# A change to a kernel

A Trainium2 kernel in raw Bass. Each change is traced through the code before it is run; then its result is given, and at the end why.

## The inputs

From the reference program:

~~~python
D_MODEL = 1024
BATCH = 1
SEQ = 1024
DEPTH = 2
N_META = 16
HEAD_DIM = 64
N_HEADS = D_MODEL // HEAD_DIM
N_A_LAYERS = DEPTH // 2
N_B_LAYERS = DEPTH - N_A_LAYERS
DECAY_LORA = 64
ICLR_LORA = 64
VRES_LORA = 32
Q_BLOCK = 128
NORM_EPS = 1e-6
GN_EPS = 64e-5
A_IN_WIDTH = 4 * D_MODEL + DECAY_LORA + ICLR_LORA
kernel_name = "yoco_rwkv7_fox_hybrid"
_drawn_inputs = setup_inputs
def setup_inputs(seed: int = 0) -> dict:
    key = jax.random.key(seed)
    ks = iter(jax.random.split(key, 40))
    D, H, NA, NB = D_MODEL, N_HEADS, N_A_LAYERS, N_B_LAYERS
    def nrm(shape, scale):
        return scale * jax.random.normal(next(ks), shape, jnp.float32)
    def unif(shape):
        return jax.random.uniform(next(ks), shape, jnp.float32, 0.05, 0.95)
    return {
        "x": nrm((BATCH, SEQ, D), 1.0),
        "meta_tokens": nrm((N_META, D), 1.0),
        "a_norm": 1.0 + nrm((NA, D), 0.1),
        "a_w_in": nrm((NA, D, A_IN_WIDTH), D ** -0.5),
        "a_shift_mu": unif((NA, A_IN_WIDTH)),
        "a_vres_down": nrm((NA - 1, D, VRES_LORA), D ** -0.5),
        "a_vres_mu": unif((NA - 1, VRES_LORA)),
        "a_vres_up": nrm((NA - 1, VRES_LORA, D), VRES_LORA ** -0.5),
        "a_vres_bias": 0.5 + nrm((NA - 1, D), 0.1),
        "a_decay_up": nrm((NA, DECAY_LORA, D), 0.5 * DECAY_LORA ** -0.5),
        "a_decay_bias": -0.5 + nrm((NA, D), 0.5),
        "a_iclr_up": nrm((NA, ICLR_LORA, D), ICLR_LORA ** -0.5),
        "a_iclr_bias": nrm((NA, D), 0.1),
        "a_k_k": 0.85 + nrm((NA, D), 0.05),
        "a_k_a": 1.0 + nrm((NA, D), 0.05),
        "a_r_k": nrm((NA, D), 0.1),
        "a_gn_w": 1.0 + nrm((NA, D), 0.1),
        "a_gn_b": nrm((NA, D), 0.02),
        "a_w_out": nrm((NA, D, D), 0.5 * D ** -0.5),
        "kv_norm": 1.0 + nrm((D,), 0.1),
        "kv_w": nrm((D, 2 * D + H), D ** -0.5),
        "kv_f_bias": 3.0 + nrm((H,), 0.5),
        "k_norm": 1.0 + nrm((HEAD_DIM,), 0.1),
        "b_norm": 1.0 + nrm((NB, D), 0.1),
        "b_w_in": nrm((NB, D, 2 * D), D ** -0.5),
        "b_q_norm": 1.0 + nrm((NB, HEAD_DIM), 0.1),
        "b_w_out": nrm((NB, D, D), 0.5 * D ** -0.5),
    }
def setup_inputs(seed=0):
    import zlib
    import numpy as np
    out = dict(_drawn_inputs(seed))
    spreads = {}
    factors = {'meta_tokens': 3.75,
     'a_decay_up': 3.6,
     'a_iclr_bias': 5.31,
     'a_k_k': 8.0,
     'a_k_a': 4.152,
     'a_gn_b': 8.0,
     'kv_norm': 4.775,
     'kv_f_bias': 2.835,
     'k_norm': 8.0,
     'b_norm': 4.862,
     'b_q_norm': 7.581}
    for name, (base, spread) in spreads.items():
        noise = np.random.default_rng([zlib.crc32(name.encode()), seed]).standard_normal(out[name].shape)
        drawn = base * np.exp(spread * noise) if base else spread * noise
        out[name] = __import__('jax').numpy.asarray(drawn.astype(out[name].dtype))
    for name, factor in factors.items():
        out[name] = (out[name] * factor).astype(out[name].dtype)
    return out
~~~

## The kernel

This version passes the check below. Parts that the changes do not touch are left out, as marked.

~~~python
from contextlib import ExitStack
import numpy as np
import concourse.bass as bass
from concourse import mybir
F32 = mybir.dt.float32
F32R = mybir.dt.float32r
BF16 = mybir.dt.bfloat16
ALU = mybir.AluOpType
ACT = mybir.ActivationFunctionType
AX = mybir.AxisListType
P = 128
D = 1024
SEQ = 1024
META = 16
T = SEQ + META
HD = 64
H = D // HD
KO = D // P
SEG = 348
TP = 3 * SEG
# ... lines 21 to 35 left out
NQ = 18
# ... lines 37 to 43 left out
param_tr param_copied param_derived pads_zero setup_dve setup_pool
x_tr x_evac xt_stored h_sq h_sumsq h_ln h_rstd xn_mul x_hi x_lo
mu_done carried shifted lora_tanh pair_params gn_params up_copied dec_done icl_done dec_tanh icl_tanh
logw cumlog iclr cum_before exp_in exp_neg exp_before chunk_end kk_raw kk_sq kk_sumsq kk_guard kk_ln kk_rn
kk_norm a_tilde r_tilde k_mix k_new k_tilde kk_a b_tilde bonus_prod bonus_sum bonus z_tanh z_gate state_zero
# ... lines 49 to 55 stand in the diff
h_loaded0 h_loaded1 fin_sum fin_tr fin_evac fin_stored0 fin_stored1
""".split()
class Signals:
    pass
def build(nc, x, meta, rows, w_in, up, w_out, kv_w, f_bias, b_w_in, b_w_out, ident_d, masks_d, levels_d,
          causal_d, out):
    ctx = ExitStack()
    with ctx:
        def sb(name, shape, dt=F32):
            return ctx.enter_context(nc.sbuf_tensor(name, shape, dt))
        S = Signals()
        for name in NAMES:
# ... lines 68 to 73 stand in the diff
        ob_scr = nc.dram_tensor("ob_scr", (KO, P, SEQ), F32, kind="Internal").ap()
        c_scr = nc.dram_tensor("c_scr", (H, 2, TP), F32, kind="Internal").ap()
# ... lines 76 to 78 left out
        all_ones = sb("all_ones", [P, P])
# ... lines 80 to 88 left out
        xh = sb("xh", [P, KO, TP], F32R)
        xl = sb("xl", [P, KO, TP], F32R)
        wr = sb("wr", [P, 2, KO, P])
        wh = sb("wh", [P, 4, KO, P], F32R)
# ... lines 93 to 106 left out
        ps = ctx.enter_context(nc.psum_tensor("ps", [P, 8, 512], F32))
        at = [0]
# ... lines 109 to 112 left out
        def carve_b(n):
            at[0] += n
            assert at[0] <= ARENA_B, at[0]
            return arena_b[:, at[0] - n:at[0]]
        h_t = carve(KO * TP).rearrange("p (k t) -> p k t", k=KO)
        sq2 = [carve(TP), carve(TP)]
        rstd = carve(TP)
# ... lines 120 to 122 left out
        at[0] = 0
        SEG_T = [(0, META + 2 * P)] + [(META + i * P, META + (i + 2) * P) for i in (2, 4, 6)]
        NSEG, SW = len(SEG_T), META + 2 * P
        reset = [carve(SW), carve(2 * P)]
        ar = carve(2 * NT * P).rearrange("p (a t) -> p a t", a=2)
        b_t, k_t, v_t = carve(3 * P), carve(3 * P), carve(3 * P)
# ... lines 129 to 134 stand in the diff
        tiles_at = at[0]
        rows_sb = [carve(4 * P).rearrange("p (a t) -> p a t", a=4) for _ in range(5)]
# ... lines 137 to 139 left out
        wu = [carve(2 * P).rearrange("p (a t) -> p a t", a=2) for _ in range(5)]
        qs = [carve(P) for _ in range(2)]
# ... lines 142 to 148 stand in the diff
        vflat = [carve_b(NT * P).rearrange("p (t x) -> p t x", t=NT) for _ in range(2)]
        pt = [carve_b(512) for _ in range(3)]
        dln = carve_b(512)
        ob = carve_b(SEQ)
# ... lines 153 to 161 stand in the diff
            return a.rearrange("p (c t) -> p c t", c=3)
        def param(c, n=1):
# ... lines 164 to 166 left out
        def f32(a):
            return a.bitcast(F32)
        TILE_TOK = [META] + [P] * KO
        TILE_AT = [0] + [META + P * i for i in range(KO)]
        N_A = 1
        N_AO = N_A + 4 * KO
        N_F = N_AO + KO
        N_B = N_F + 1
        N_BO = N_B + 4 * KO
        A_ORDER = [Q_MUK, Q_MUV, Q_MUR, Q_MUZ]
        UNITS = [(qb_, kt) for qb_ in range(2) for kt in range(4 * qb_ + 5)]
        NU = len(UNITS)
# ... lines 179 to 188 left out
        NCH = 22
        B_G, B_SM, B_ST, B_PV = (0, 1), (2, 3), (4, 5), (6, 7)
        def chunk(p, local):
            return NCH * p + NCH - 2 + local
        def order(e, more):
            at_ = [[] for _ in range(NU)]
# ... lines 195 to 200 left out
            if more and e == 1:
                for i in range(3):
                    at_[i] += [("proj", 2, i)]
                    at_[5 + i] += [("proj", 3, i)]
                at_[4] += [("vrow", 0, i) for i in range(2)]
# ... lines 206 to 211 stand in the diff
                at_[12] += [("maxrow", 1 - e)]
            steps = [("scores", e, 0), ("scores", e, 1)]
            if e == 0 or more:
                steps = [("stack", 1 - e)] + steps
# ... lines 216 to 230 left out
        B_US, B_Y, B_P, B_X, B_GA = 0, 1, (2, 3), (4, 5), (6, 7)
# ... lines 232 to 239 left out
        def local_cols(u):
            s_ = 0 if u < 3 else (u - 1) // 2
            c0 = (u - TILES_IN[s_][0] + (1 if s_ else 0)) * P
# ... lines 243 to 250 stand in the diff
        def round_order(s_, chain, front, weights):
            body, places = [], 0
            for g in ROUNDS[s_]:
                for kind in ([("rows", g), None, ("amat", g), None]
                             + sum(([("p", g, l), None, ("x", g, l), None] for l in range(LEVELS[g])), [])
                             + [("q", g), None, ("w", g), None]):
                    body.append(kind)
                    places += kind is None
            fill = [[] for _ in range(places)]
            start = places - 16
            if chain:
                prev = TILES_IN[s_ - 1]
                slots = [("chain", u, i) for u in prev for i in range(5)]
                for i, c in enumerate(slots):
                    fill[i * (9 if s_ else 12) // len(slots)].append(c)
            if front:
                at_ = AT_LATER
                if s_ == 0:
                    at_ = AT_FIRST
                for a, c in zip(at_, FRONT):
                    fill[start + a].append(c)
                if weights and s_ == 3:
                    fill[0] = [("scale", 2), ("scale", 3)] + fill[0]
                    fill[5] += [("split", 2)]
                    fill[8] += [("split", 3)]
                if weights and s_ == 1:
                    fill[3] += [("scale", 0), ("scale", 1)]
                if weights and s_ == 2:
                    fill[7] += [("split", 0)]
                    fill[10] += [("split", 1)]
            if chain:
                fill[places - 7].append(("gn1",))
                fill[places - 5].append(("gn2",))
                fill[places - 3].append(("gn3",))
            steps, i = [], 0
            for b in body:
                if b is None:
                    steps += fill[i]
                    i += 1
# ... lines 290 to 295 stand in the diff
        @block.sync
        def _(sp_):
            sync = sp_
            for dst, src in ((ident[:, :], ident_d), (masks[:, :], masks_d), (levels[:, :], levels_d),
                             (causal_f, causal_d), (fb_in[0:H, :], f_bias)):
                sync.dma_start(dst, src).then_inc(S.consts_loaded, 16)
# ... lines 302 to 307 left out
            def load_w(n, src, slot, wait):
                if wait is not None:
                    sync.wait_ge(S.w_lo, wait)
                    if not isinstance(wait, int):
                        sync.sem_inc(S.w_asked, 1)
                sync.dma_start(wr[:, slot, :, 0:src.shape[2]], src).then_inc(W_LOADED[slot], 16)
# ... lines 314 to 318 left out
            sync.wait_ge(S.x_lo, KO)
            sync.dma_start(upall, up).then_inc(S.up_loaded, 16)
            with sync.Fori(0, KO) as p:
                cols = [sync.snap(p * P + base) for base in (D, 2 * D, 0, 3 * D)]
# ... lines 323 to 342 stand in the diff
                for j, (w, col) in enumerate(((kvw, cols[0]), (bw, cols[0]), (kvw, cols[1]), (bw, cols[1]))):
                    load_w(None, w[:, :, bass.ds(col, P)], (N_B + j) % 2, 4 * p + N_B + j)
# ... lines 345 to 352 stand in the diff
            out_v = out.rearrange("(t p) c -> p t c", p=P)
            def load_h(m):
                if m >= 2:
                    sync.wait_ge(S.fin_sum, m - 1)
                sync.dma_start(hres[m % 2], xt_scr[:, m * TP + META:m * TP + T]).then_inc(H_LOADED[m % 2], 16)
# ... lines 358 to 370 left out
        def _(pool):
# ... lines 372 to 394 left out
            def round_pool(p, s_, steps):
                F = NSEG * p + s_ + 1
                s1 = (s_ + 1) % NSEG
                t0, t1 = SEG_T[s1]
                n = t1 - t0
                dst = slice(3 * P - n, 3 * P)
                for st_ in steps:
                    kind = st_[0]
                    if kind in ("k", "v", "r", "z") and st_[1] < 2:
                        continue
                    if kind == "scale":
                        scale_a(p + 1, st_[1])
                    elif kind == "low":
                        pool.wait_ge(S.cumlog, F + 1)
                        pool.tensor_tensor(lw[:, 0:n], cum[:, 0:n], lw[:, 0:n], ALU.subtract).then_inc(S.cum_before, 1)
                    elif kind == "v":
                        pool.wait_ge(S.k_mix, F + 1)
                        pool.wait_ge(S.shifted, 4 * F + 2)
                        pool.wait_ge(S.kk_raw, F + 1)
                        pool.tensor_tensor(kr[:, 0:n], kr[:, 0:n], mix[:, 0:n], ALU.mult).then_inc(S.k_new, 1)
                        pool.wait_ge(S.exp_neg, F + 1)
                        pool.wait_ge(S.k_new, F + 1)
                        if not (isinstance(F, int) and F == 0):
                            pool.wait_ge(S.a_done, 2 * tiles_before(p + (s1 == 0), s1))
                        pool.tensor_tensor(k_t[:, dst], kr[:, 0:n], cum[:, 0:n], ALU.mult).then_inc(S.k_tilde, 1)
                    elif kind == "r":
                        pool.wait_ge(S.kk_norm, F + 1)
                        pool.wait_ge(S.kk_sumsq, F + 1)
                        pool.tensor_tensor(sq[:, 0:n], kk[:, 0:n], aa[:, 0:n], ALU.mult).then_inc(S.kk_a, 1)
                        pool.wait_ge(S.kk_a, F + 1)
                        pool.tensor_tensor(b_t[:, dst], sq[:, 0:n], cum[:, 0:n], ALU.mult).then_inc(S.b_tilde, 1)
                    elif kind == "gn3":
                        i = NSEG * p + s_ - 1
                        sg = (s_ - 1) % NSEG
                        g0, g1 = SEG_T[sg]
                        pool.wait_ge(S.out_ready, i + 1 + NSEG)
                        pair = p - 1 if s_ == 0 or s_ == NSEG else p
                        dst_ = oa_scr[pair] if isinstance(p, int) else \
                            oa_scr[bass.ds(pair, 1)].rearrange("a p t -> (a p) t")
                        pool.dma_start(dst_[:, g0:g1], y_t[:, g0:g1]).then_inc(S.out_stored, 16)
                        pool.wait_ge(S.out_stored, 16 * i + 16)
                        pool.sem_inc(S.out_free, 1)
            for j in range(4):
                scale_a(0, j)
            round_pool(0, -1, FRONT)
            round_pool(0, 0, round_order(0, False, True, False))
            with pool.Fori(0, KO - 1) as p:
# ... lines 442 to 449 stand in the diff
            pool.dma_start(xt_scr, h_t.rearrange("p k t -> p (k t)")).then_inc(S.h_stored, 16)
            pool.wait_ge(S.c_lo, 1)
# ... lines 452 to 455 left out
            pool.wait_ge(S.x_lo, 3 * KO)
# ... lines 457 to 467 left out
            def store_ob(p, dst):
# ... lines 469 to 471 left out
                pool.sem_inc(S.ob_free, 1)
# ... lines 473 to 475 left out
            with pool.Fori(0, KO - 2) as p:
                for j in range(1, 4):
                    scale_b(p + 1, j)
                scale_b(p + 2, 0)
# ... lines 480 to 485 stand in the diff
        def _(act):
            def split_hi(slot, loaded, scaled, hi_free, width=P, slot_hi=None):
                if scaled is None:
                    act.wait_ge(W_LOADED[slot], loaded)
                else:
                    act.wait_ge(S.w_scaled, scaled)
                if hi_free is not None:
# ... lines 493 to 508 stand in the diff
                act.activation(rstd, rstd, ACT.Exp, scale=-0.5).then_inc(S.h_rstd, 1)
                for k in range(KO):
                    act.wait_ge(S.xn_mul, KO * r + k + 1)
                    act.activation(xh[:, k, :], sq2[k % 2], ACT.Copy).then_inc(S.x_hi, 1)
            normalise(0)
            split_hi(0, None, 1, None, slot_hi=3)
            act.wait_ge(S.proj_done, 1)
# ... lines 516 to 521 stand in the diff
                    act.wait_ge(S.proj_done, after)
                act.activation(wh[:, j, :, :], wr[:, (N_A + j) % 2, :, :], ACT.Copy).then_inc(S.w_hi, 1)
            def round_act_a(p, s_, steps):
                F = NSEG * p + s_ + 1
                begin = isinstance(F, int) and F == 0
# ... lines 527 to 531 left out
                def mu(j, name):
                    act.wait_ge(S.proj_done, 4 * F + j + 2)
# ... lines 534 to 539 left out
                    act.activation(mut[j][:, 1:n + 1], ps[:, B_GA[(0, 1, 0, 0)[j]], 0:n], ACT.Copy, scale=q(name))\
                        .then_inc(S.mu_done, 1)
                for st_ in steps:
# ... lines 543 to 549 stand in the diff
                        if s1 == 0:
                            act.wait_ge(S.up_loaded, 16)
                            if not begin:
                                act.wait_ge(S.icl_done, F)
                            src = upall[:, q_ * P:(q_ + 1) * P] if isinstance(q_, int) else upall[:, bass.ds(q_ * P, P)]
                            act.activation(upf, src, ACT.Copy).then_inc(S.up_copied, 1)
# ... lines 556 to 640 left out
                    elif kind == "gn2":
# ... lines 642 to 647 left out
                        act.activation(gsq[:, 0:g1 - g0], gsq[:, 0:g1 - g0], ACT.Exp, scale=-0.5).then_inc(S.gn_rstd, 1)
            act.sem_inc(S.gn_ln, 1)
            for j in range(4):
                split_a(0, j, None)
            act.wait_ge(S.setup_dve, 15)
            round_act_a(0, -1, FRONT)
            round_act_a(0, 0, round_order(0, False, True, False))
            with act.Fori(0, KO - 1) as p:
# ... lines 656 to 677 stand in the diff
            act.wait_ge(S.f_logit, 1)
            act.activation(brs[0:H, :], bsq[0:H, :], ACT.Abs).then_inc(S.f_abs, 1)
# ... lines 680 to 684 left out
            act.activation(chi[0:H, :], bsq[0:H, :], ACT.Copy).then_inc(S.c_hi, 1)
# ... lines 686 to 688 left out
            def split_b(p, j):
                act.wait_ge(S.w_scaled, 4 * p + N_AO + 6 + j)
                act.wait_ge(S.b_done, NCH * p + (15, 20, 25, 31)[j])
                act.activation(wh[:, (N_B + j) % 2, :, :], wr[:, (N_B + j) % 2, :, :], ACT.Copy).then_inc(S.w_hi, 1)
            def round_act(p, steps, c_next):
# ... lines 694 to 700 stand in the diff
                            if first and j == 0:
                                split_hi((N_B + 1) % 2, None, N_AO + 3, N_B)
                            else:
                                split_b(p, j + 1)
                        act.wait_ge(S.b_done, n_ + 1)
                        if i == 0 and not first:
                            if j < 2:
                                act.wait_ge(S.stacked, 10 * p + 10)
# ... lines 709 to 782 left out
            def c_rows_of(head):
# ... lines 784 to 801 stand in the diff
                    split_hi(n % 2, 16 * (n // 2 + 1), None, N_B + m + 1)
# ... lines 803 to 805 left out
                act.activation(fo[m % 2].rearrange("p (b t) c -> p b (t c)", b=2), ps[:, 4 + 2 * (m % 2):6 + 2 * (m % 2), :],
                               ACT.Copy).then_inc(S.fin_evac, 1)
        @block.vector
        def _(dve):
            def split_lo(slot, n, width=P, raw=None):
                dve.wait_ge(S.w_hi, n + 1)
                dve.tensor_tensor(wl[:, slot, :, 0:width], wr[:, slot if raw is None else raw, :, 0:width],
                                  f32(wh[:, slot, :, 0:width]), ALU.subtract).then_inc(S.w_lo, 1)
# ... lines 814 to 861 left out
            for a in (b_t, k_t, v_t):
                dve.memset(a[:, 0:OFF], 0.0).then_inc(S.setup_dve, 1)
            dve.memset(mut_lo[:, 0:1], 0.0).then_inc(S.setup_dve, 1)
            dve.memset(pc[:, 0:1], 1.0).then_inc(S.setup_dve, 1)
            dve.memset(f32(wl[:, 1, 0, 0:1]), 0.0).then_inc(S.w_lo, 1)
            dve.wait_ge(S.setup_dve, 18)
            dve.sem_inc(S.gn_centred, 1)
            dve.sem_inc(S.gn_scaled, 1)
            dve.sem_inc(S.out_ready, NSEG)
            split_lo(3, 0, raw=0)
# ... lines 872 to 877 stand in the diff
                F = NSEG * p + s_ + 1
                begin = isinstance(F, int) and F == 0
# ... lines 880 to 885 left out
                def shift(out_, j, keep):
                    dve.wait_ge(S.mu_done, 4 * F + j + 2)
                    dve.scalar_tensor_tensor(out_, ps[:, B_GA[(0, 1, 0, 0)[j]], 0:n], q(keep), mut[j][:, 0:n],
                                             ALU.mult, ALU.add).then_inc(S.shifted, 1)
# ... lines 890 to 892 left out
                for st_ in steps:
# ... lines 894 to 900 stand in the diff
                            src = param(0, NQ * KO).rearrange("p (q k) -> p q k", k=KO)
                            src = src[:, :, q_:q_ + 1] if isinstance(q_, int) else src[:, :, bass.ds(q_, 1)]
                            dve.tensor_copy(pp[:, :].unsqueeze(2), src).then_inc(S.pair_params, 1)
# ... lines 904 to 907 left out
                        dve.tensor_scalar(aa[:, 0:n], aa[:, 0:n], 0.5, 0.5, ALU.mult, ALU.add).then_inc(S.iclr, 1)
# ... lines 909 to 994 left out
                    elif kind in ("gn1", "gn3"):
# ... lines 996 to 1002 left out
                        else:
# ... lines 1004 to 1009 left out
                            dve.tensor_tensor(y_s, y_s, bon[:, g0:g1], ALU.add).then_inc(S.gn_bonus, 1)
# ... lines 1011 to 1015 left out
            round_dve_a(0, -1, FRONT)
            round_dve_a(0, 0, round_order(0, False, True, False))
            with dve.Fori(0, KO - 1) as p:
# ... lines 1019 to 1046 stand in the diff
            dve.wait_ge(S.proj_done, AFTER_A + N_F + 1)
            g = G[N_F % 2]
            dve.tensor_scalar(seg3(bsq[0:H, :]), g[0:H], fb_in[0:H, :], None, ALU.add).then_inc(S.f_logit, 1)
            dve.wait_ge(S.x_lo, 3 * KO)
# ... lines 1051 to 1065 left out
            dve.tensor_tensor(clo[0:H, :], bsq[0:H, :], f32(chi[0:H, :]), ALU.subtract).then_inc(S.c_lo, 1)
# ... lines 1067 to 1069 left out
            dve.sem_inc(S.o_norm, 2)
            dve.sem_inc(S.o_gated, 1)
            def round_dve(p, steps):
# ... lines 1073 to 1079 stand in the diff
                    elif kind == "sumsq":
                        j, i = st_[1:]
# ... lines 1082 to 1112 left out
                    elif kind == "weighted":
                        e, w = st_[1:]
                        qb_, kt = UNITS[w]
                        if kt == 4 * qb_ + 4:
                            b = slice(e * HD, (e + 1) * HD)
                            dve.wait_ge(S.d_recip, 4 * p + 2 * e + qb_ + 1)
                            if e == 0 and qb_ == 0:
                                dve.wait_ge(S.ob_free, p + 1)
                            dve.tensor_tensor(ob[b, qb_ * 512:(qb_ + 1) * 512], ps[b, B_PV[qb_], :], dln[b, :], ALU.mult)\
                                .then_inc(S.o_norm, 1)
                            if e and qb_:
                                dve.wait_ge(S.o_norm, 4 * p + 6)
                                dve.wait_ge(S.bz_gate, p + 1)
                                dve.scalar_tensor_tensor(ob, ob, 0.5, zg[:, META:T], ALU.mult, ALU.mult)\
# ... lines 1127 to 1141 stand in the diff
                if m >= 2:
                    dve.wait_ge(S.fin_tr, m - 1)
                g = 2 * (m % 2)
                dve.tensor_tensor(fin[m % 2], ps[:, g:g + 2, :].rearrange("p b c -> p (b c)"), hres[m % 2],
                                  ALU.add).then_inc(S.fin_sum, 1)
                if m + 2 < KO:
# ... lines 1148 to 1158 stand in the diff
                return mm
            def over(group, lhs, src):
                for c in range(3):
                    mm = pe.matmul(group[:, c, :], lhs, src[:, c * SEG:(c + 1) * SEG], start=True, stop=True)
                return mm
            def sum_squares(r):
                for k in range(KO):
                    pe.wait_ge(S.h_sq, KO * r + k + 1)
                    for c in range(3):
                        mm = pe.matmul(G[0][:, c, :], all_ones[:, :], sq2[k % 2][:, c * SEG:(c + 1) * SEG],
                                       start=(k == 0), stop=(k == KO - 1))
                    mm.then_inc(S.h_sumsq, 1)
            pe.wait_ge(S.consts_loaded, 80)
            for t in range(NT):
# ... lines 1173 to 1176 left out
                for k in range(KO):
                    mm = pe.transpose(ps[:, 2 * (t % 2) + k // 4, (k % 4) * P:(k % 4) * P + n],
# ... lines 1179 to 1191 left out
            def round_pe_a(p, s_, steps):
# ... lines 1193 to 1199 left out
                def product(j, bank, part):
                    if part == 0:
                        pe.wait_ge(S.w_lo, 4 * q_ + N_A + j + 2)
                    for k in range(*PARTS[part]):
                        pe.matmul(bank, wh[:, j, k, :], xh[:, k, t0:t1], start=(k == 0), stop=False)
                        pe.matmul(bank, wl[:, j, k, :], xh[:, k, t0:t1], start=False, stop=False)
                        mm = pe.matmul(bank, wh[:, j, k, :], xl[:, k, t0:t1], start=False, stop=(k == KO - 1))
                    if part == 2:
                        mm.then_inc(S.proj_done, 1)
                for st_ in steps:
# ... lines 1210 to 1327 left out
                    elif kind == "chain":
# ... lines 1329 to 1351 left out
                        else:
                            for e in range(2):
# ... lines 1354 to 1356 left out
                                mm = pe.matmul(ps[d, B_Y, 0:P], rows_u[:, 3, d], am[e][:, 3 * P:], start=False,
                                               stop=True, skip_group_check=True)
                            mm.then_inc(S.y_done, 1)
                    elif kind in ("gn1", "gn2"):
# ... lines 1361 to 1370 left out
                        else:
                            pe.wait_ge(S.gn_centred, i + 2)
# ... lines 1373 to 1375 left out
            round_pe_a(0, -1, FRONT)
            round_pe_a(0, 0, round_order(0, False, True, False))
            with pe.Fori(0, KO - 1) as p:
# ... lines 1379 to 1396 stand in the diff
            def round_pe(p, steps):
                first = isinstance(p, int) and p < 0
                for st_ in steps:
# ... lines 1400 to 1406 left out
                    if kind == "proj":
                        slot = (N_B + j) % 2
# ... lines 1409 to 1411 left out
                        for k in range(KO):
                            pe.matmul(bank[:, 0:SEG], wh[:, slot, k, :], xh[:, k, t], start=(k == 0), stop=False)
                            pe.matmul(bank[:, 0:SEG], wl[:, slot, k, :], xh[:, k, t], start=False, stop=False)
                            mm = pe.matmul(bank[:, 0:SEG], wh[:, slot, k, :], xl[:, k, t], start=False,
# ... lines 1416 to 1422 left out
                    elif kind == "vrow":
# ... lines 1424 to 1426 left out
                        for t in range(7) if i == 0 else range(7, NT):
                            n_k, c0 = min(P, T - t * P), (t - 7 * i) * HD
                            mm = pe.matmul(bank[0:n_k, c0:c0 + HD], vb[d, t * P:t * P + n_k], ident[d, d],
                                           start=True, stop=True)
                        mm.then_inc(S.b_done, 1)
                    elif kind == "smax":
# ... lines 1433 to 1447 left out
                        if k1 > m0:
                            c0 = max(m0, k0)
                            mm = pe.matmul(bank[:, c0 - k0:k1 - k0], identb[:, :], causal[:, P + c0 - m0:P + k1 - m0],
                                           start=False, stop=True, skip_group_check=True)
                        mm.then_inc(S.smax_done, 1)
                    elif kind == "maxrow":
                        e = st_[1]
                        pe.wait_ge(S.mcol_ready, 2 * (p + 1 - e) + e + 1)
                        for a in range(2):
                            for t in range(4):
                                mm = pe.matmul(ps[0:1, B_SM[a], t * P:(t + 1) * P], mcol[:, 4 * a + t:4 * a + t + 1],
                                               ident[:, :], start=True, stop=True)
                            mm.then_inc(S.m_row_done, 1)
                    elif kind == "scores":
# ... lines 1462 to 1472 left out
                        mm = pe.matmul(o, kb2[e][0:HD + 3, ks], qb2[e][0:HD + 3, qs_], start=False,
                                       stop=(n_diag == 0), skip_group_check=True)
                        if n_diag:
                            mm = pe.matmul(ps[0:n_k, B_ST[w % 2], 0:n_diag], identb[:, 0:n_k],
# ... lines 1477 to 1493 left out
                round_pe(p, order(0, True))
                round_pe(p, order(1, True))
# ... lines 1496 to 1502 stand in the diff
                    pe.wait_ge(S.fin_evac, m - 1)
                for t in range(KO):
# ... lines 1505 to 1518 stand in the diff
    from concourse.bass_utils import run_bass_kernel_spmd
    a = {k: np.asarray(v) for k, v in inputs.items()}
# ... lines 1521 to 1556 left out
~~~

## The check

Each version is built for the chip and then run in the instruction-level simulator with its race detector on. The run must end, and the outputs must be finite and agree with the reference within bounds. A version can fail by a data race, a semaphore race, a deadlock, NaN or inf, wrong values, a read of memory that it has not written, or a refusal by the build. The simulator fills memory that was never written with NaN and refuses most reads of bytes that still belong to an earlier tile.

## Change 1, to the kernel above

~~~diff
--- before.py
+++ after.py
@@ -49,7 +49,7 @@
 tr_done rows_ready a_done a_masked q_done q_copied p_done p_masked x_done x_copied wu_done wu_copied
 u_done u_ready s_done s_ready s_scaled y_done y_copied
 gn_mean gn_centred gn_sq gn_var gn_ln gn_rstd gn_scaled gn_affine gn_bonus out_ready out_stored out_free
-o_loaded0 o_loaded1 xt_loaded res_added
+o_loaded0 o_loaded1 xt_loaded0 xt_loaded1 h_acc res_added
 f_logit f_abs f_exp f_ln f_min f_log f_cum c_scaled c_hi c_lo c_stored h_stored setup_b setup_bp
 b_done b_evac hn_sq hn_ln hn_rstd hn_full st_hi stacked c_rows0 c_rows1 bz_tanh bz_gate
 smax_done smax mcol_ready m_row_done m_row st_done p_exp pv_done d_ln d_recip o_norm o_gated ob_stored ob_free
@@ -68,6 +68,7 @@
             S.__dict__[name] = ctx.enter_context(nc.semaphore(name))
         X_LOADED, W_LOADED = (S.x_loaded0, S.x_loaded1), (S.w_loaded0, S.w_loaded1)
         O_LOADED, FIN_STORED = (S.o_loaded0, S.o_loaded1), (S.fin_stored0, S.fin_stored1)
+        XT_LOADED = (S.xt_loaded0, S.xt_loaded1)
         H_LOADED, C_ROWS = (S.h_loaded0, S.h_loaded1), (S.c_rows0, S.c_rows1)
         xt_scr = nc.dram_tensor("xt_scr", (P, KO * TP), F32, kind="Internal").ap()
         oa_scr = nc.dram_tensor("oa_scr", (KO, P, TP), F32, kind="Internal").ap()
@@ -129,6 +130,7 @@
         zz, bon, y_t = (carve(T) for _ in range(3))
         upall, lo, upf = carve(D), carve(TP), carve(P)
         st, pc = carve(P), carve(2 * NT)
+        front_at = at[0]
         mut = [carve(SW + 1) for _ in range(4)]
         sq, mix, lw, cum, aa, kr, kk, rr, e_in = (carve(SW) for _ in range(9))
         gsq = carve(SW)
@@ -142,7 +144,7 @@
         us, sp = carve(P), carve(P)
         at[0] = tiles_at
         mut_lo = carve(TP + 1)
-        at[0] = KO * TP
+        at[0] = front_at
         osq = [carve(TP), carve(TP)]
         at[0] = 0
         kb, qb, zb, vb, bsq, brs, zg = (carve_b(TP) for _ in range(7))
@@ -153,9 +155,9 @@
         mcol = carve_b(KO)
         mpart = carve_b(3 * KO)
         at[0] = 0
+        obq = [carve_b(SEQ), carve_b(SEQ)]
         fin = [carve_b(SEQ), carve_b(SEQ)]
         fo = [carve_b(SEQ).rearrange("p (t c) -> p t c", t=KO) for _ in range(2)]
-        obq = [carve_b(SEQ), carve_b(SEQ)]
         hres = [carve_b(SEQ), carve_b(SEQ)]
         G = [ps[:, 0:3, 0:SEG], ps[:, 3:6, 0:SEG]]
         def seg3(a):
@@ -206,6 +208,13 @@
             if e == 0:
                 at_[0] = [("vrow", 1, 0), ("vrow", 1, 1)] + at_[0]
                 at_[10] += [("gate",)]
+            if more and e == 1:
+                at_[9] += [("wsplit",)]
+            if not more:
+                for i in range(4 - e):
+                    at_[(6 if e == 0 else 2) + 2 * i] += [("orow", 4 * e + i)]
+                if e == 0:
+                    at_[3] += [("wsplit",)]
             if e == 0 or more:
                 for i in range(NS):
                     at_[2 + i * 9 // NS] += [("smax", 1 - e, i)]
@@ -243,8 +252,8 @@
             return slice(c0, c0 + P)
         def tiles_before(p, s_):
             return NT * p + TILES_IN[s_][0]
-        AT_LATER = [0, 2, 3, 4, 5, 6, 7, 8, 8, 9, 10, 12, 11, 13, 14]
-        AT_FIRST = [-12, -10, -8, -6, -4, -2, 2, 4, 5, 6, 8, 12, 10, 13, 14]
+        AT_LATER = [0, 1, 2, 3, 4, 5, 6, 7, 8, 9, 10, 12, 11, 13, 15]
+        AT_FIRST = [-12, -10, -8, -6, -4, -2, 2, 4, 5, 6, 8, 12, 10, 13, 15]
         PARTS = ((0, 3), (3, 6), (6, KO))
         FRONT = ([("low",)] + [("k", i) for i in range(3)] + [("v", i) for i in range(3)] + [("r", 0), ("kks",)]
                  + [("r", 1), ("r", 2), ("bsum",)] + [("z", i) for i in range(3)])
@@ -290,6 +299,13 @@
                 else:
                     steps.append(b)
             return steps
+        def last_round_order():
+            steps = []
+            for st_ in round_order(NSEG - 1, True, False, False):
+                steps.append(st_)
+                if st_[0] in ("x", "w"):
+                    steps.append(("orow", 6 if st_[0] == "w" else st_[2]))
+            return steps
         def tail_order():
             return [("chain", u, i) for u in TILES_IN[3] for i in range(5)] + [("gn1",), ("gn2",), ("gn3",)]
         block = ctx.enter_context(nc.Block())
@@ -323,20 +339,21 @@
                 for j, col in enumerate(cols):
                     load_w(None, wi[:, :, bass.ds(col, P)], (N_A + j) % 2, 4 * p + N_A + j)
             wo = w_out.rearrange("(k p) n -> p k n", p=P)
+            for n in (N_AO, N_AO + 1):
+                load_w(n, wo[:, :, (n - N_AO) * P:(n - N_AO + 1) * P], n % 2, n)
+            sync.wait_ge(S.z_gate, NSEG * KO)
+            sync.wait_ge(S.b_tilde, NSEG * KO)
+            for k in range(KO):
+                sync.wait_ge(S.out_free, NSEG * (k + 2))
+                if k >= 2:
+                    sync.wait_ge(S.x_lo, KO + k - 1)
+                sync.dma_start(osq[k % 2][:, 0:T], oa_scr[k][:, 0:T]).then_inc(O_LOADED[k % 2], 16)
             for m in range(KO):
-                if m == 0:
-                    sync.wait_ge(S.out_free, NSEG * KO + NSEG)
-                    sync.dma_start(h_t.rearrange("p k t -> p (k t)"), xt_scr).then_inc(S.xt_loaded, 16)
-                    for k in range(KO):
-                        if k >= 2:
-                            sync.wait_ge(S.x_lo, KO + k - 1)
-                        sync.dma_start(osq[k % 2][:, 0:T], oa_scr[k][:, 0:T]).then_inc(O_LOADED[k % 2], 16)
-                        if k == 0:
-                            load_w(N_AO, wo[:, :, 0:P], N_AO % 2, N_AO)
-                        if k == 1:
-                            load_w(N_AO + 1, wo[:, :, P:2 * P], (N_AO + 1) % 2, N_AO + 1)
-                elif m >= 2:
-                    load_w(N_AO + m, wo[:, :, m * P:(m + 1) * P], (N_AO + m) % 2, N_AO + m)
+                if m >= 2:
+                    sync.wait_ge(XT_LOADED[m % 2], 16 * (m // 2))
+                sync.dma_start(h_t[:, m, :], xt_scr[:, m * TP:(m + 1) * TP]).then_inc(XT_LOADED[m % 2], 16)
+            for m in range(2, KO):
+                load_w(N_AO + m, wo[:, :, m * P:(m + 1) * P], (N_AO + m) % 2, N_AO + m)
             load_w(N_F, kvw[:, :, 2 * D:2 * D + H], N_F % 2, N_F)
             with sync.Fori(0, KO) as p:
                 cols = [sync.snap(p * P + base) for base in (0, D)]
@@ -345,8 +362,9 @@
             bwo = b_w_out.rearrange("(k p) n -> p k n", p=P)
             for k in range(2):
                 load_w(N_BO + k, bwo[:, :, k * P:(k + 1) * P], (N_BO + k) % 2, N_BO + k)
-            sync.wait_ge(S.ob_free, KO + 1)
+            sync.wait_ge(S.stacked, 10 * KO)
             for k in range(KO):
+                sync.wait_ge(S.ob_free, k + 2)
                 if k >= 2:
                     sync.wait_ge(S.x_lo, 3 * KO + k - 1)
                 sync.dma_start(obq[k % 2], ob_scr[k]).then_inc(O_LOADED[k % 2], 16)
@@ -442,8 +460,9 @@
                 for s_ in range(1, NSEG):
                     round_pool(p, s_, round_order(s_, True, True, True))
                 round_pool(p + 1, 0, round_order(0, True, True, True))
-            for s_ in range(1, NSEG):
-                round_pool(KO - 1, s_, round_order(s_, True, s_ < NSEG - 1, False))
+            for s_ in range(1, NSEG - 1):
+                round_pool(KO - 1, s_, round_order(s_, True, True, False))
+            round_pool(KO - 1, NSEG - 1, last_round_order())
             round_pool(KO, 0, tail_order())
             scale_w(N_F % 2, C_KVN, 16 * (N_F // 2 + 1), H)
             pool.wait_ge(S.res_added, KO)
@@ -480,6 +499,8 @@
                 store_ob(p, ob_scr[bass.ds(p, 1)].rearrange("a p t -> (a p) t"))
             for j in range(1, 4):
                 scale_b(KO - 1, j)
+            pool.wait_ge(W_LOADED[N_BO % 2], 16 * (N_BO // 2 + 1))
+            pool.sem_inc(S.w_scaled, 1)
             store_ob(KO - 2, ob_scr[KO - 2])
             store_ob(KO - 1, ob_scr[KO - 1])
         @block.scalar
@@ -493,16 +514,14 @@
                     act.wait_ge(S.proj_done, hi_free + AFTER_A)
                 act.activation(wh[:, slot if slot_hi is None else slot_hi, :, 0:width], wr[:, slot, :, 0:width], ACT.Copy).then_inc(S.w_hi, 1)
             def normalise(r):
-                for k in range(KO):
-                    if k >= 2:
-                        act.wait_ge(S.h_sumsq, KO * r + k - 1)
-                    if r:
-                        act.wait_ge(S.res_added, k + 1)
-                    else:
+                if r == 0:
+                    for k in range(KO):
+                        if k >= 2:
+                            act.wait_ge(S.h_sumsq, k - 1)
                         act.wait_ge(S.x_evac, NT)
                         act.wait_ge(S.pads_zero, 1)
-                    act.activation(sq2[k % 2], h_t[:, k, :], ACT.Square).then_inc(S.h_sq, 1)
-                act.wait_ge(S.h_sumsq, KO * (r + 1))
+                        act.activation(sq2[k % 2], h_t[:, k, :], ACT.Square).then_inc(S.h_sq, 1)
+                act.wait_ge(S.h_sumsq, KO + r)
                 act.wait_ge(S.setup_dve, 3)
                 act.activation(seg3(rstd), G[0], ACT.Ln, scale=1.0 / D, bias=EPS_RMS).then_inc(S.h_ln, 1)
                 act.wait_ge(S.h_ln, r + 1)
@@ -516,6 +535,10 @@
             act.activation(seg3(mut_lo[:, 1:]), G[0], ACT.Copy, scale=param(C_LORA)).then_inc(S.mu_done, 1)
             act.wait_ge(S.shifted, 1)
             act.activation(lo[0:LORA, :], lo[0:LORA, :], ACT.Tanh).then_inc(S.lora_tanh, 1)
+            def split_row(r, k):
+                act.wait_ge(O_LOADED[k % 2], 16 * (KO // 2 * (r // 2) + k // 2 + 1))
+                src = osq[k % 2] if r == 1 else obq[k % 2]
+                act.activation(xh[:, k, 0:src.shape[1]], src, ACT.Copy).then_inc(S.x_hi, 1)
             def split_a(q_, j, after):
                 act.wait_ge(S.w_scaled, 4 * q_ + j + 2)
                 if after is not None:
@@ -543,7 +566,9 @@
                     kind = st_[0]
                     if kind in ("k", "v", "r", "z") and st_[1] < 2:
                         continue
-                    if kind == "split":
+                    if kind == "orow":
+                        split_row(1, st_[1])
+                    elif kind == "split":
                         split_a(p + 1, st_[1], 4 * (NSEG * p + 3) + st_[1] + 2)
                     elif kind == "low":
                         act.wait_ge(S.pair_params, q_ + 1)
@@ -656,22 +681,22 @@
                 for s_ in range(1, NSEG):
                     round_act_a(p, s_, round_order(s_, True, True, True))
                 round_act_a(p + 1, 0, round_order(0, True, True, True))
-            for s_ in range(1, NSEG):
-                round_act_a(KO - 1, s_, round_order(s_, True, s_ < NSEG - 1, False))
+            for s_ in range(1, NSEG - 1):
+                round_act_a(KO - 1, s_, round_order(s_, True, True, False))
+            for n in (N_AO, N_AO + 1):
+                split_hi(n % 2, 16 * (n // 2 + 1), None, N_AO)
+            act.wait_ge(S.setup_dve, 20)
+            round_act_a(KO - 1, NSEG - 1, last_round_order())
             round_act_a(KO, 0, tail_order())
-            def split_rows(r, width):
-                for k in range(KO):
-                    act.wait_ge(O_LOADED[k % 2], 16 * (KO // 2 * (r // 2) + k // 2 + 1))
-                    act.activation(xh[:, k, 0:width], (osq if r == 1 else obq)[k % 2][:, 0:width], ACT.Copy)\
-                        .then_inc(S.x_hi, 1)
-            for n in (N_AO, N_AO + 1):
-                split_hi(n % 2, 16 * (n // 2 + 1), None, n - 1)
-                if n == N_AO:
-                    act.wait_ge(S.setup_dve, 20)
-                    split_rows(1, TP)
-            for m in range(KO - 2):
+            split_row(1, KO - 1)
+            for m in range(KO):
                 n = N_AO + m + 2
-                split_hi(n % 2, 16 * (n // 2 + 1), None, n - 1)
+                if m < KO - 2:
+                    split_hi(n % 2, 16 * (n // 2 + 1), None, n - 1)
+                act.wait_ge(S.res_added, m + 1)
+                if m >= 3:
+                    act.wait_ge(S.h_acc, m - 2)
+                act.activation(sq2[m % 2] if m else rstd, h_t[:, m, :], ACT.Square).then_inc(S.h_sq, 1)
             normalise(1)
             n = N_F
             split_hi(n % 2, None, N_AO + 1, n - 1, H)
@@ -694,7 +719,19 @@
                 first = isinstance(p, int) and p < 0
                 for st_ in steps:
                     kind = st_[0]
-                    if kind == "proj":
+                    if kind == "wsplit":
+                        if isinstance(p, int):
+                            act.wait_ge(W_LOADED[(N_BO + 1) % 2], 16 * ((N_BO + 1) // 2 + 1))
+                            act.wait_ge(S.b_done, NCH * KO - 2)
+                            act.activation(wh[:, (N_BO + 1) % 2, :, :], wr[:, (N_BO + 1) % 2, :, :], ACT.Copy)\
+                                .then_inc(S.w_hi, 1)
+                        else:
+                            split_b(p + 1, 0)
+                    elif kind == "orow":
+                        if st_[1] == 0:
+                            act.wait_ge(S.b_done, NCH * KO - 2)
+                        split_row(3, st_[1])
+                    elif kind == "proj":
                         j, i = st_[1:]
                         n_ = chunk(p, (L_K, L_Q, L_V, L_Z)[j] + i)
                         if i == 0 and j < 3:
@@ -784,18 +821,14 @@
                 return c_scr[bass.ds(head, 1)].rearrange("a b t -> (a b) t")
             split_hi((N_B + 0) % 2, None, N_AO + 2, N_B - 1)
             round_act(-1, first_round(), [c_scr[0], None])
+            split_b(0, 0)
             with act.Fori(0, KO - 1) as p:
-                split_b(p, 0)
                 rows_c = [c_rows_of(act.snap(2 * p + 2)), c_rows_of(act.snap(2 * p + 1))]
                 round_act(p, order(0, True), rows_c)
                 round_act(p, order(1, True), rows_c)
             round_act(KO - 1, order(0, False), [None, c_scr[2 * KO - 1]])
             round_act(KO - 1, order(1, False), None)
-            for n in (N_BO, N_BO + 1):
-                act.wait_ge(W_LOADED[n % 2], 16 * (n // 2 + 1))
-                act.activation(wh[:, n % 2, :, :], wr[:, n % 2, :, :], ACT.Copy).then_inc(S.w_hi, 1)
-                if n == N_BO:
-                    split_rows(3, SEQ)
+            split_row(3, KO - 1)
             for m in range(KO):
                 n = N_BO + m + 2
                 if m < KO - 2:
@@ -872,6 +905,11 @@
             dve.wait_ge(S.mu_done, 1)
             dve.scalar_tensor_tensor(seg3(lo), G[0], param(C_NLORA), seg3(mut_lo[:, 0:TP]), ALU.mult, ALU.add)\
                 .then_inc(S.shifted, 1)
+            def split_row(r, k):
+                dve.wait_ge(S.x_hi, KO * r + k + 1)
+                src = osq[k % 2] if r == 1 else obq[k % 2]
+                dve.tensor_tensor(xl[:, k, 0:src.shape[1]], src, f32(xh[:, k, 0:src.shape[1]]), ALU.subtract)\
+                    .then_inc(S.x_lo, 1)
             def split_lo_a(q_, j):
                 split_lo(j, 4 * q_ + N_A + j, raw=(N_A + j) % 2)
             def round_dve_a(p, s_, steps):
@@ -894,7 +932,9 @@
                     kind = st_[0]
                     if kind in ("k", "v", "r", "z") and st_[1] < 2:
                         continue
-                    if kind == "split":
+                    if kind == "orow":
+                        split_row(1, st_[1])
+                    elif kind == "split":
                         split_lo_a(p + 1, st_[1])
                     elif kind == "low":
                         if s1 == 0:
@@ -1019,28 +1059,30 @@
                 for s_ in range(1, NSEG):
                     round_dve_a(p, s_, round_order(s_, True, True, True))
                 round_dve_a(p + 1, 0, round_order(0, True, True, True))
-            for s_ in range(1, NSEG):
-                round_dve_a(KO - 1, s_, round_order(s_, True, s_ < NSEG - 1, False))
-            round_dve_a(KO, 0, tail_order())
-            dve.wait_ge(S.out_free, NSEG * KO + NSEG)
+            for s_ in range(1, NSEG - 1):
+                round_dve_a(KO - 1, s_, round_order(s_, True, True, False))
+            for n in (N_AO, N_AO + 1):
+                split_lo(n % 2, n)
+            dve.wait_ge(S.b_tilde, NSEG * KO)
+            dve.wait_ge(S.z_gate, NSEG * KO)
             for a in osq:
                 dve.memset(a[:, T:TP], 0.0).then_inc(S.setup_dve, 1)
             dve.wait_ge(S.setup_dve, 20)
-            def split_rows(r, width):
-                for k in range(KO):
-                    dve.wait_ge(S.x_hi, KO * r + k + 1)
-                    dve.tensor_tensor(xl[:, k, 0:width], (osq if r == 1 else obq)[k % 2][:, 0:width], f32(xh[:, k, 0:width]), ALU.subtract)\
-                        .then_inc(S.x_lo, 1)
-            split_lo(N_AO % 2, N_AO)
-            split_rows(1, TP)
-            split_lo((N_AO + 1) % 2, N_AO + 1)
-            dve.wait_ge(S.xt_loaded, 16)
+            round_dve_a(KO - 1, NSEG - 1, last_round_order())
+            round_dve_a(KO, 0, tail_order())
+            split_row(1, KO - 1)
             for m in range(KO):
                 dve.wait_ge(S.proj_done, AFTER_A + N_AO + m + 1)
+                dve.wait_ge(XT_LOADED[m % 2], 16 * (m // 2 + 1))
                 dve.tensor_tensor(seg3(h_t[:, m, :]), G[(N_AO + m) % 2], seg3(h_t[:, m, :]), ALU.add)\
                     .then_inc(S.res_added, 1)
                 if m + 2 < KO:
                     split_lo((N_AO + m) % 2, N_AO + m + 2)
+                if m:
+                    dve.wait_ge(S.h_sq, KO + m + 1)
+                    if m > 1:
+                        dve.wait_ge(S.h_acc, m - 1)
+                    dve.tensor_tensor(rstd, rstd, sq2[m % 2], ALU.add).then_inc(S.h_acc, 1)
             normalise(1)
             split_lo(N_F % 2, N_F, H)
             dve.wait_ge(S.x_lo, 3 * KO)
@@ -1073,7 +1115,14 @@
                 first = isinstance(p, int) and p < 0
                 for st_ in steps:
                     kind = st_[0]
-                    if kind == "proj":
+                    if kind == "wsplit":
+                        if isinstance(p, int):
+                            split_lo((N_BO + 1) % 2, N_BO + 1)
+                        else:
+                            split_lo(N_B % 2, 4 * p + 8 + N_B)
+                    elif kind == "orow":
+                        split_row(3, st_[1])
+                    elif kind == "proj":
                         j, i = st_[1:]
                         if i == 0 and j < 3:
                             split_lo((N_B + j + 1) % 2, 4 * p + 4 + N_B + j + 1)
@@ -1127,15 +1176,13 @@
                                     .then_inc(S.o_gated, 1)
             split_lo(N_B % 2, N_B)
             round_dve(-1, first_round())
+            split_lo(N_B % 2, N_B + 4)
             with dve.Fori(0, KO - 1) as p:
-                split_lo(N_B % 2, 4 * p + 4 + N_B)
                 round_dve(p, order(0, True))
                 round_dve(p, order(1, True))
             round_dve(KO - 1, order(0, False))
             round_dve(KO - 1, order(1, False))
-            split_lo(N_BO % 2, N_BO)
-            split_rows(3, SEQ)
-            split_lo((N_BO + 1) % 2, N_BO + 1)
+            split_row(3, KO - 1)
             for m in range(KO):
                 dve.wait_ge(S.proj_done, AFTER_A + N_B + m + 1)
                 dve.wait_ge(H_LOADED[m % 2], 16 * (m // 2 + 1))
@@ -1148,11 +1195,11 @@
                     split_lo((N_BO + m) % 2, N_BO + m + 2)
         @block.tensor
         def _(pe):
-            def products(group, slot, width=P, segs=3, seg=SEG):
+            def products(group, slot, width=P, segs=3, seg=SEG, channels=range(KO)):
                 for c in range(segs):
                     acc = group[0:width, c, 0:seg]
                     t = slice(c * seg, (c + 1) * seg)
-                    for k in range(KO):
+                    for k in channels:
                         pe.matmul(acc, wh[:, slot, k, 0:width], xh[:, k, t], start=(k == 0), stop=False)
                         pe.matmul(acc, wl[:, slot, k, 0:width], xh[:, k, t], start=False, stop=False)
                         mm = pe.matmul(acc, wh[:, slot, k, 0:width], xl[:, k, t], start=False, stop=(k == KO - 1))
@@ -1379,18 +1426,28 @@
                 for s_ in range(1, NSEG):
                     round_pe_a(p, s_, round_order(s_, True, True, True))
                 round_pe_a(p + 1, 0, round_order(0, True, True, True))
-            for s_ in range(1, NSEG):
-                round_pe_a(KO - 1, s_, round_order(s_, True, s_ < NSEG - 1, False))
+            for s_ in range(1, NSEG - 1):
+                round_pe_a(KO - 1, s_, round_order(s_, True, True, False))
+            round_pe_a(KO - 1, NSEG - 1, last_round_order())
             round_pe_a(KO, 0, tail_order())
-            pe.wait_ge(S.x_lo, 2 * KO)
-            for m in range(KO):
+            pe.wait_ge(S.w_lo, N_AO + 3)
+            pe.wait_ge(S.gn_rstd, NSEG * KO)
+            pe.wait_ge(S.gn_centred, NSEG * KO + 1)
+            for k in range(KO):
+                pe.wait_ge(S.x_lo, KO + k + 1)
+                for n in (N_AO, N_AO + 1):
+                    mm = products(G[n % 2], n % 2, channels=[k])
+                    if k == KO - 1:
+                        mm.then_inc(S.proj_done, 1)
+            for m in range(2, KO):
                 n = N_AO + m
                 pe.wait_ge(S.w_lo, n + 2)
                 if m >= 2:
                     pe.wait_ge(S.res_added, m - 1)
                 products(G[n % 2], n % 2).then_inc(S.proj_done, 1)
             pe.wait_ge(S.res_added, KO)
-            sum_squares(1)
+            pe.wait_ge(S.h_acc, KO - 1)
+            over(G[0], all_ones[:, :], rstd).then_inc(S.h_sumsq, 1)
             pe.wait_ge(S.x_lo, 3 * KO)
             pe.wait_ge(S.w_lo, N_F + 2)
             products(G[N_F % 2], N_F % 2, H).then_inc(S.proj_done, 1)
@@ -1496,7 +1553,6 @@
             round_pe(KO - 1, order(0, False))
             round_pe(KO - 1, order(1, False))
             pe.wait_ge(S.o_norm, 4 * KO + 2)
-            pe.wait_ge(S.x_lo, 4 * KO)
             def back(m):
                 pe.wait_ge(S.fin_sum, m + 1)
                 if m >= 2:
@@ -1505,14 +1561,21 @@
                     mm = pe.transpose(ps[:, 4 + 2 * (m % 2) + t // 4, (t % 4) * P:(t % 4 + 1) * P],
                                       fin[m % 2][:, t * P:(t + 1) * P], ident[:, :])
                 mm.then_inc(S.fin_tr, 1)
-            for m in range(KO):
-                n = N_BO + m
-                pe.wait_ge(S.w_lo, n + 2)
-                if m >= 2:
-                    pe.wait_ge(S.fin_sum, m - 1)
-                products(ps[:, 2 * (m % 2):2 * (m % 2) + 2, :], n % 2, P, 2, 512).then_inc(S.proj_done, 1)
-                if m:
-                    back(m - 1)
+            def bank_pair(m):
+                return ps[:, 2 * (m % 2):2 * (m % 2) + 2, :]
+            pe.wait_ge(S.w_lo, N_BO + 3)
+            for k in range(KO):
+                pe.wait_ge(S.x_lo, 3 * KO + k + 1)
+                for m in range(2):
+                    mm = products(bank_pair(m), (N_BO + m) % 2, P, 2, 512, channels=[k])
+                    if k == KO - 1:
+                        mm.then_inc(S.proj_done, 1)
+            back(0)
+            for m in range(2, KO):
+                pe.wait_ge(S.w_lo, N_BO + m + 2)
+                pe.wait_ge(S.fin_sum, m - 1)
+                products(bank_pair(m), (N_BO + m) % 2, P, 2, 512).then_inc(S.proj_done, 1)
+                back(m - 1)
             back(KO - 1)
 def kernel(**inputs):
     import concourse.bacc as bacc
~~~

### Trace

1. The diff, in order.
- Names: `xt_loaded` becomes `xt_loaded0/1`; `h_acc` is new.
- Arena: `osq` moves from KO*TP to `front_at`. `obq` moves to the start of arena_b, ahead of `fin` and `fo`.
- `order`: new steps `wsplit` and `orow`. `AT_LATER`/`AT_FIRST` shift places. `last_round_order` is new.
- Sync: w_out loads and osq loads move earlier, h_t loads go per channel, obq loads go per `ob_free`.
- Pool: the last round is renamed, and a `sem_inc(S.w_scaled, 1)` is added.
- ACT: squares move beside the residual; `split_row`, `wsplit`, `split_b(p + 1, 0)`.
- DVE: the same splits, plus accumulation into `rstd`.
- PE: `products(channels=[k])` over two open groups; one `over(G[0], ..., rstd)` replaces the second sum of squares.

2. Where does `osq` lie? `reset` takes 528, `ar` 2304, `b_t/k_t/v_t` 1152, `zz/bon/y_t` 3120, `upall/lo/upf` 2196, `st/pc` 146, so `front_at` is 9446. `osq` is 9446 to 11534, over `mut`, `sq`, `mix`, `lw` and 180 columns of `cum`; `gsq` starts at 12986 and is clear. Could a front still use those bytes? Sync waits `S.z_gate, NSEG * KO` and `S.b_tilde, NSEG * KO`, and DVE waits both before its memsets. The printed readers close: `k_new` and `k_tilde` precede `b_tilde` on Pool, and z is last in FRONT. Other readers are in left-out lines.

3. Does `osq` hit `h_t` (0 to 8352)? No. It does meet `sq2[1]` (9396 to 10440) and `rstd` (10440 to 11484). ACT writes `rstd` at m=0 after `res_added` 1, which needs the product increment at k=7, after x_lo 16. Every osq row has been split by then. h_t loads follow osq row 7 on sync, which waited `out_free` 36, the old guard.

4. Last round order. One 16-place round has six levels, so "x" gives rows 0 to 5 and "w" gives 6; row 7 follows the tail. Row k waits `out_free` 4(k+2): 8, 12, ..., 32, and 36 only for row 7. Row 6 needs pair 6, stored in round (7,0), already past. A wait cycle is not found. xh is free because ACT's `split_hi(..., None, N_AO)` waits proj_done for all of phase A (1+128=129), given that AFTER_A is 96, which is left out.

5. Place shifts: k0 now runs at place 1, after "amat" in the body, so `a_done` for k_tilde at place 6 is still issued earlier on PE. Split 2 at 5 precedes r0 at 7; split 3 at 8 precedes z0 at 11; split 0 at 7 follows k2 at 3. All engines share the list.

6. PE w_out: w_lo N_AO+3=36 means splits 33 and 34 done. Slot 1 fills G[1], banks 3 to 5; slot 0 fills G[0], banks 0 to 2. Each segment has its own bank and `start=(k == 0)` occurs once per bank, so the Trainium skill's rule that a second first_mm clears a bank's bits is not met. Tail readers of banks 0 to 5 on ACT and DVE precede `gn_rstd` 32 and `gn_centred` 33 (one preload).

7. Residual loop. m=0: square into rstd. m=1: DVE waits h_sq 10, h_acc becomes 1. m=2: h_acc 2. m=3: ACT waits h_acc 1 before reusing sq2[1]. m=7: h_acc 7, which PE awaits. h_sumsq becomes 9 and `normalise(1)` waits KO+1=9. `split_hi` for n=35+m waits proj_done 130+m, product m; nothing circular. XT_LOADED waits 16*(m//2+1), one transfer outstanding per semaphore.

8. Phase B memory: `obq` 0 to 2048 lies within kb and qb (2088). Sync waits `stacked` 80, and the writer of kb uses 10*p+10 as its reuse guard. Row k waits ob_free k+2; the last needs 9. `fin` lands on zb and vb, written only after PE's final products. `hres` is unchanged and follows row 7. xh rows wait b_done 174 = 22*6+20+22, the end of pair 7's projections.

9. `wsplit` counts. In round p, `split_b(p + 1, 0)` waits b_done 22(p+1)+15, the end of V at places 0 to 2, before place 9. w_scaled needed is 4(p+1)+39: 43 at p=0, 67 at p=6. Scaled weights: 34 after N_F, plus 32 for eight pairs, is 66. The 67th is Pool's new `pool.sem_inc(S.w_scaled, 1)` for N_BO=74. Load 74 waits w_lo 74, split 72, in round 6: no deadlock.

10. Is that 67th increment ordered after the 66th? Pool issues `scale_b(KO - 1, 3)` (n=73, slot 1), then `pool.wait_ge(W_LOADED[N_BO % 2], 16 * (N_BO // 2 + 1))`, a wait on slot 0's load, then the bare `sem_inc`. Load 74 depends on w_lo 74, that is split 72 of slot 0; it depends on nothing that scale 73 finishes. No printed line waits for w_scaled 66 first.

11. The Trainium skill says, on engine versus sequencer instructions, that the sequencer waits for prior instructions only to be dispatched, so a standalone increment may fire while the engine instruction is in flight. ACT's `split_b(6, 3)` waits 4*6+33+6+3=66. With 65 completed, either scale 73 or the bare increment can make 66. In the second case ACT copies wr slot 1 before or while Pool scales it. The body of `scale_b` is left out; a trailing wait inside it would close this, but none is printed.

12. Do other bare increments share this? `out_ready`, `gn_centred`, `o_norm` preloads come before engine increments; `out_free` and `ob_free` follow a wait for the store. Only this one trails engine increments of its own semaphore.

13. End: w_lo 77 covers splits 74 and 75; banks 0 to 3 are distinct per group; x_lo 3*KO+k+1 paces rows; `back(0)` before m=2 waits fin_sum 1, which needs only product 0. That closes.

14. Weighing: memory overlays, counts and groups hold on the printed lines. The one opening is w_scaled at 66, met by two unordered increments. It would be reported as a semaphore race if the detector separates sequencer from engine order; if it treats one engine's increments as ordered, the version would pass. The forecast leans to the race, with real doubt.

Verdict before the run: it fails with a semaphore race (chance of passing: 50 in 100).

### Result

The version failed with a semaphore race.

~~~text
SemaphoreRace: Activation (I-2313) waits for semaphore $108 w_scaled >= 66, which can be met by Pool (I-660) (incremented it to 66) and also by Pool (I-662) (incremented it to 67): on hardware the wait may pass after either.
~~~

## Trying a fix

Steps 10 and 11 found it: I-660 is the last `scale_b(KO - 1, 3)`, I-662 the bare `pool.sem_inc(S.w_scaled, 1)`, and the >= 66 is `split_b(6, 3)`. The repair has Pool wait for its own 66th increment before the bare one.

~~~diff
--- before.py
+++ after.py
@@ -501,4 +501,5 @@
                 scale_b(KO - 1, j)
             pool.wait_ge(W_LOADED[N_BO % 2], 16 * (N_BO // 2 + 1))
+            pool.wait_ge(S.w_scaled, N_AO + 4 * KO + 1)
             pool.sem_inc(S.w_scaled, 1)
             store_ob(KO - 2, ob_scr[KO - 2])
~~~

`N_AO + 4 * KO + 1` is 33 + 32 + 1 = 66, the count that scale 73 reaches, so the increment to 67 comes after the one that `split_b(6, 3)` counts. Pool waits there only for its own earlier work, so no cycle is added, and no total changes. What remains is a second fault behind this message, in the new overlays of `osq` and `obq` or in the early row splits, whose other readers are partly left out. Chance of passing: 77 in 100.

The patched version passed the check.

The run confirms that ordering the 67th increment after the 66th clears the race, and it reported no second fault in the new overlays or row splits; the patched version was not run on a chip. The patch cures the fault and gives up only Pool's freedom to signal load 74 before scaling 73 completes. Naming I-660 as that scaling rests on the left-out body of `scale_b`. ACT waiting on `W_LOADED` itself was not tried. The `wsplit` of the loop also serves pairs whose weights Pool must scale first, so its last pass would have to be taken out of the loop for that.

## Why change 1 failed

An increment that a wait for at least a count did not count is safe when it is ordered after the wait, or after the increments that the wait counted. The bare one had neither order. The Trainium skill's page on PSUM gives the ground: the sequencer waits only for dispatch. Before the change ACT waited on `W_LOADED` itself. A chip could be harmed too: ACT could copy wr slot 1 before or during the scaling (not run).

The trace in hindsight. Step 8 is incomplete in one place: `fin` starts at 2048 and qb ends at 2088, so `fin` also covers the last 40 columns of qb. Step 13 leaves out one wait: `fin_sum` 1 needs the first `hres` load as well as product 0. Steps 10 and 11 decided it and hold. Recounted and right: 43 and 67 in step 9, 66 in step 11, `front_at` 9446, h_sumsq 9, b_done 174. The first run settles the doubts of steps 11 and 14, the body of `scale_b` and whether the detector separates the two increments: it named both. Left-out lines carry the levels and ROUNDS of step 4, AFTER_A there, and the ob_free store in step 12.

To carry over. When a change adds a bare `sem_inc` to a semaphore that compute instructions of the same engine increment, look at each wait for at least a count that does not count it. The bare increment is safe when it is ordered after that wait, or after the increments that the wait counts. A wait on the last of those increments before the bare one gives the second order; a wait on an unrelated load gives neither.
